# A change to a kernel

A Trainium2 kernel in raw Bass. Each change is traced through the code before it is run; then its result is given, and at the end why.

## The inputs

From the reference program:

~~~python
D_MODEL = 1024
BATCH = 1
SEQ = 1024
DEPTH = 1
CHUNK = 64
MIX_WIDTH = D_MODEL
CONV_WIDTH = MIX_WIDTH // 2
CONV_KERNEL = 31
HGRN_WIDTH = MIX_WIDTH - CONV_WIDTH
HGRN_HEAD_DIM = 128
HGRN_HEADS = HGRN_WIDTH // HGRN_HEAD_DIM
IN_WIDTH = 2 * CONV_WIDTH + 4 * HGRN_WIDTH
D_FF = -(-8 * D_MODEL // (3 * 256)) * 256
N_MOD = 6
EPS = 1e-6
kernel_name = "hymba_conformer_hgrn2_adaln_block"
_drawn_inputs = setup_inputs
def setup_inputs(seed: int = 0) -> dict:
    key = jax.random.key(seed)
    ks = jax.random.split(key, 20)
    nrm = lambda k, shape, s: jax.random.normal(k, shape, jnp.float32) * s
    gain = lambda k, shape: 1.0 + nrm(k, shape, 0.05)
    return {
        "x": nrm(ks[0], (BATCH, SEQ, D_MODEL), 1.0),
        "c": nrm(ks[1], (BATCH, D_MODEL), 1.0),
        "w_ada": nrm(ks[2], (DEPTH, D_MODEL, N_MOD * D_MODEL), D_MODEL ** -0.5),
        "b_ada": nrm(ks[3], (DEPTH, N_MOD * D_MODEL), 0.02),
        "g_pre_mix": gain(ks[4], (DEPTH, D_MODEL)),
        "g_post_mix": gain(ks[5], (DEPTH, D_MODEL)),
        "w_in": nrm(ks[6], (DEPTH, D_MODEL, IN_WIDTH), D_MODEL ** -0.5),
        "conv_w": nrm(ks[7], (DEPTH, CONV_KERNEL, CONV_WIDTH), CONV_KERNEL ** -0.5),
        "conv_b": nrm(ks[8], (DEPTH, CONV_WIDTH), 0.02),
        "conv_ln_g": gain(ks[9], (DEPTH, CONV_WIDTH)),
        "conv_ln_b": nrm(ks[10], (DEPTH, CONV_WIDTH), 0.02),
        "hgrn_lower_bounds": nrm(ks[11], (DEPTH, HGRN_WIDTH), 0.1),
        "hgrn_norm_g": gain(ks[12], (DEPTH, HGRN_HEAD_DIM)),
        "w_out": nrm(ks[13], (DEPTH, MIX_WIDTH, D_MODEL), MIX_WIDTH ** -0.5),
        "g_pre_ffn": gain(ks[14], (DEPTH, D_MODEL)),
        "g_post_ffn": gain(ks[15], (DEPTH, D_MODEL)),
        "w_ffn_in": nrm(ks[16], (DEPTH, D_MODEL, 2 * D_FF), D_MODEL ** -0.5),
        "w_ffn_out": nrm(ks[17], (DEPTH, D_FF, D_MODEL), D_FF ** -0.5),
    }
def setup_inputs(seed=0):
    import zlib
    import numpy as np
    out = dict(_drawn_inputs(seed))
    spreads = {}
    factors = {'conv_b': 6.503, 'conv_ln_g': 2.985, 'conv_ln_b': 8.0, 'hgrn_norm_g': 3.073}
    for name, (base, spread) in spreads.items():
        noise = np.random.default_rng([zlib.crc32(name.encode()), seed]).standard_normal(out[name].shape)
        drawn = base * np.exp(spread * noise) if base else spread * noise
        out[name] = __import__('jax').numpy.asarray(drawn.astype(out[name].dtype))
    for name, factor in factors.items():
        out[name] = (out[name] * factor).astype(out[name].dtype)
    return out
~~~

## The kernel

This version passes the check below. Parts that the changes do not touch are left out, as marked.

~~~python
from contextlib import ExitStack
import concourse.bass as bass
from concourse import mybir
F32 = mybir.dt.float32
F32R = mybir.dt.float32r
BF16 = mybir.dt.bfloat16
I32 = mybir.dt.int32
ALU = mybir.AluOpType
ACT = mybir.ActivationFunctionType
AX_X = mybir.AxisListType.X
ds = bass.ds
P = 128
D = 1024
S = 1024
KT = D // P
TT = S // P
HALF = 512
# ... lines 18 to 20 left out
TAPS = 31
# ... lines 22 to 26 left out
EPS = 1e-6
HALVES = [1, 2, 4, 8, 16, 32, 64]
RAW = 2
WS = 3
N_IN = 6 * 4
N_OUT = KT
ROW_C, ROW_BADA, ROW_GPRE1, ROWS_FIRST, ROW_GPOST1, ROW_GPRE2, ROW_GPOST2 = 0, 8, 56, 64, 64, 72, 80
ROW_CB, ROW_LNG, ROW_LNB, ROW_LB, ROW_NG, ROWS = 88, 92, 96, 100, 104, 105
CONV_KINDS = (("gate", 4), ("val", 0), ("i", 16), ("f", 12), ("q", 8))
CHUNKS = [(kind, t, base + t) for t in range(4) for kind, base in CONV_KINDS] + [("og", t, 20 + t) for t in range(4)]
SLOTS = ["VT", "VT", "DIAG", "DIAG"] + ["S"] * 7 + ["KDT", "KDT", "C", "C", "O", "O", "OT", "OT"]
# ... lines 38 to 42 left out
U_AT = 16
OUT_HIGH = 5
ADA_RING = 2
# ... lines 46 to 56 stand in the diff
F0 = N_IN + N_OUT
PLAIN = [("G", 0), ("U", 0), ("G", 1), ("U", 1)]
# ... lines 59 to 65 left out
OPERAND = [A11, A12, S3, S4, S1, A22, S2]
# ... lines 67 to 93 left out
class Tally:
    def __init__(self, eng, sem):
        self.eng, self.sem, self.n = eng, sem, 0
    def done(self, instruction):
        instruction.then_inc(self.sem, 1)
        self.n += 1
    def wait(self, behind=0):
        self.eng.wait_ge(self.sem, self.n - behind)
# ... lines 102 to 113 left out
    return sum(SLOTS[m] in kinds for m in range(n))
A_HEAD = slot_count(ACT_SLOTS, len(SLOTS))
D_HEAD = len(SLOTS) - A_HEAD
def build(nc, t_in, out):
# ... lines 118 to 126 left out
    with ctx:
        def sem(name):
            return ctx.enter_context(nc.semaphore(name))
# ... lines 130 to 135 left out
        def keep(name, shape, dt=F32):
            return ctx.enter_context(nc.sbuf_tensor(name, shape, dt))
        ident = keep("ident", [P, P])
        ones = keep("ones", [P, P])
        masks, rows_a = group([("masks", [P, len(HALVES), P // 2], F32), ("rows_a", [ROWS, P], F32)])
        ring_m_r, = group([("ring_m_r", [P, HALF], F32R)])
        ring_m = keep("ring_m", [P, HALF])
        keep("ring_m_rest", [P, P // 2])
        rows_b = keep("rows_b", [TAPS * CT, P])
        vec = keep("vec", [P, ROWS])
# ... lines 146 to 152 stand in the diff
        one_less_lb = keep("one_less_lb", [P, HEADS])
        ss = keep("ss", [P, 4, TT])
        rs = keep("rs", [P, 4, TT])
        ggb_r, = group([("ggb_r", [P, D], F32R)])
        ggb = keep("ggb", [P, D])
        scale_bias = keep("scale_bias", [P, KT])
# ... lines 159 to 161 left out
        w_hi = keep("w_hi", [P, WS, D], F32R)
        w_lo = keep("w_lo", [P, WS, D], F32R)
        ha_hi = keep("ha_hi", [P, 4, S], F32R)
        ha_lo = keep("ha_lo", [P, 4, S], F32R)
        hb_hi = keep("hb_hi", [P, 4, S], F32R)
        hb_lo = keep("hb_lo", [P, 4, S], F32R)
        x0, ada0 = group([("x0", [P, TT, D], F32), ("ada0", [P, KT + SHIFT_TILES, D], F32)])
        qk, f, tt, vt, v, pmat, kdt, state, on, ot, y4, og, ada, sg, u, masks_late, keys, late_taps, late_next = group([
# ... lines 170 to 172 left out
            ("ada", [P, 2, D], F32), ("sg", [P, S], F32), ("u", [P, S + TAPS - 1], F32),
            ("masks_late", [P, len(HALVES), P // 2], F32), ("keys", [P, 2, HALF], F32), ("late_taps", [P, S], F32), ("late_next", [P, 2, S], F32)])
        ln_sum_, ln_sum_sq, ln_sq = sg, u[:, 0:S], ada
        _, ada_late, cond = group([("before_ada_late", [P, 2 * (N_OUT - WS) + TT + 6, D], F32),
# ... lines 177 to 183 stand in the diff
        _, early_full = group([("before_early_full", [P, 2 * (N_OUT - WS) + TT + 6, D], F32),
                               ("early_full", [P, 2, 4, HALF], F32)])
# ... lines 186 to 189 left out
        _, t_lo_f, _, gate = group([("before_t_lo_f", [P, TT + 2 + 6, D], F32), ("t_lo_f", [P, 3, 4, HALF], F32),
# ... lines 191 to 193 left out
        pair = [ctx.enter_context(nc.psum_tensor(f"pair{i}", [P, S], F32)) for i in range(4)]
        def bank(i):
            return pair[i // 2][:, (i % 2) * HALF:(i % 2 + 1) * HALF]
# ... lines 197 to 201 left out
        vec_ready = sem("vec_ready")
        cond_ready = sem("cond_ready")
        x_loaded = [sem(f"x_loaded{i}") for i in range(TT)]
        x1_loaded = [sem(f"x1_loaded{i}") for i in range(4)]
        tile_loaded = [sem(f"tile_loaded{i}") for i in range(KT)]
# ... lines 207 to 223 stand in the diff
        ss_ready = sem("ss_ready")
        xs_ready = sem("xs_ready")
# ... lines 226 to 229 left out
        h_ready = sem("h_ready")
        raw_loaded = [sem(f"raw_loaded{i}") for i in range(RAW)]
        w_split = sem("w_split")
        w_used = sem("w_used")
        hi_done = sem("hi_done")
        chunk_evac = sem("chunk_evac")
        u_evac = sem("u_evac")
# ... lines 237 to 256 left out
        tap_done = sem("tap_done")
# ... lines 258 to 260 left out
        act_self = sem("act_self")
        dve_self = sem("dve_self")
        pool_self = sem("pool_self")
# ... lines 264 to 305 left out
        def bank_freed(t, n):
            if SLOTS[n] in ACT_SLOTS:
                return act_slots, A_HEAD * t + slot_count(ACT_SLOTS, n) + 1
# ... lines 309 to 314 stand in the diff
            return ada0[:, KT + kt if kt < SHIFT_TILES else kt - SHIFT_TILES, :]
        def slot_done(t, n):
# ... lines 317 to 319 left out
        def chunk_freed(g):
            kind, t, _ = CHUNKS[g]
            if kind == "val":
                return u_evac, t + 1
            return chunk_evac, sum(k != "val" for k, _, _ in CHUNKS[:g + 1])
# ... lines 325 to 339 left out
        def backwards(src, first):
            return at(src, first + P - 1, [[P, 4], [-1, P]])
# ... lines 342 to 384 left out
        def out_pair(i):
            return pair[i + 2 if i < 2 else i % 2]
        def modulated(call, g):
            return full_act if g % 2 else full_ready, 8 * (call - 1) + g // 2 + 1
        def modulated_to(g):
# ... lines 390 to 396 stand in the diff
                eng.wait_ge(s_, n)
            eng.sem_inc(passed, 1)
        block = ctx.enter_context(nc.Block())
        @block.sync
        def _(sp):
# ... lines 402 to 421 left out
            def load_scale(kt):
                sp.dma_start(ada0[:, kt, :], w_ada_d[:, KT + kt, :]).then_inc(tile_loaded[kt], 16)
            def load_shift(kt):
                if kt >= SHIFT_TILES:
                    sp.wait_ge(scale_summed, kt - SHIFT_TILES + 1)
                sp.dma_start(shift_tile(kt), w_ada_d[:, kt, :]).then_inc(shift_loaded[kt], 16)
            def load_first(g, q):
                base, rows = CHUNKS[g][2], slice(4 * q, 4 * q + 4)
                sp.dma_start(first_raw[:, g, q * HALF:(q + 1) * HALF].rearrange("p (kt c) -> p kt c", kt=4),
                             w_in_d[:, rows, base * P:(base + 1) * P]).then_inc(first_raw_loaded[2 * g + q], 16)
            def load_x(i):
# ... lines 433 to 458 stand in the diff
                if 0 < g < N_IN + WS - 4:
# ... lines 460 to 478 left out
            sp.wait_ge(tap_done, HEADS * TAP_STEPS)
# ... lines 480 to 492 left out
            def load_half(e, k):
                base = e * P + (D_FF if k[0] == "b" else 0)
                rows = slice(0, 4) if k[1] == "0" else slice(4, 8)
# ... lines 496 to 564 left out
        def _(pool):
# ... lines 566 to 593 left out
            def split(j, loads, free, to=None, after_ring=False):
                apart(pool, (raw_loaded[j % RAW], loads), *([(w_used, free)] if free is not None else []),
                      *([(ring_free, 1)] if after_ring else []))
                hi, lo = to if to is not None else (w_hi[:, j % WS, :], w_lo[:, j % WS, :])
# ... lines 598 to 620 left out
            def mix_head(t):
                pool.wait_ge(act_slots, A_HEAD * (t + 1))
                pool.wait_ge(*chunk_freed(20 + t))
# ... lines 624 to 626 left out
            def split_first(g, q):
# ... lines 628 to 630 left out
                me.wait()
                for cols in QUARTERS[2 * q:2 * q + 2]:
                    i_ = pool.tensor_tensor(w_lo[:, g, cols], first_raw[:, g, cols], w_hi[:, g, cols], ALU.subtract)
                i_.then_inc(w_split if q else first_split, 1)
            mask_late()
# ... lines 636 to 646 stand in the diff
                if g > 20:
# ... lines 648 to 658 left out
            def split_plain(g):
                apart(pool, (raw_loaded[g % RAW], raw_count(g)))
                if g >= F0 + WS:
                    pool.wait_ge(w_used, g - WS + 1)
# ... lines 663 to 666 left out
                me.wait()
                pool.tensor_tensor(w_lo[:, g % WS, :], src, w_hi[:, g % WS, :], ALU.subtract).then_inc(w_split, 1)
# ... lines 669 to 781 left out
            for n, i in enumerate(LAST[:-2]):
                pool.wait_ge(tail_read, TT + n + 1)
                pool.wait_ge(x1_back[i // 2], 16)
                pool.tensor_tensor(x1[:, i, :], x1[:, i, :], last_tmp[:, n % 2, :], ALU.add).then_inc(tail_done, 1)
        @block.scalar
        def _(act):
            me = Tally(act, act_self)
            def root_mean_square(src, junk, col, which, count):
                me.done(act.activation(junk, src, ACT.Square, accum_out=ss[:, which, col:col + 1]))
                me.wait()
                return act.activation(rs[:, which, col:col + 1], ss[:, which, col:col + 1], ACT.Sqrt,
                                      scale=1.0 / count, bias=EPS)
            a = lambda t, n: t.rearrange("l (r c) -> (l r) c", c=P)
            act.dma_start(rows_a[ROW_C:ROW_C + KT, :], a(t_in["c"], KT)).then_inc(first_loaded, 16)
            act.dma_start(rows_a[ROW_BADA:ROW_BADA + 48, :], a(t_in["b_ada"], 48)).then_inc(first_loaded, 16)
            act.dma_start(rows_a[ROW_GPRE1:ROW_GPRE1 + KT, :], a(t_in["g_pre_mix"], KT)).then_inc(first_loaded, 16)
# ... lines 798 to 801 left out
                act.dma_start(rows_a[row:row + n, :], a(t_in[name], n)).then_inc(vec_loaded, 16)
# ... lines 803 to 808 stand in the diff
                    kt, half = turn_group(g)
                    if g % 2:
                        act.wait_ge(turned, 16 * call + g + 1)
                        if g > 1:
                            act.wait_ge(h_ready, 16 * call + g - 1)
                        act.activation(full(g), bank(4 * call + g % 4), ACT.Identity, scale=gs[:, call, kt:kt + 1],
                                       bias=mod[:, 24 * call + kt:24 * call + kt + 1]).then_inc(full_act, 1)
                    act.wait_ge(*modulated(call, g))
                    dst = (ha_hi if kt < 4 else hb_hi)[:, kt % 4, half * HALF:(half + 1) * HALF]
                    act.activation(dst, full(g), ACT.Copy).then_inc(hi_ready, 1)
            def squares(tiles):
                for i in tiles:
                    act.wait_ge(x_loaded[i], 16)
                    root_mean_square(x0[:, i, :], w_hi[:, 2, :], i, 0, D).then_inc(ss_ready, 1)
            def full_and_high(g):
# ... lines 824 to 852 stand in the diff
            act.preload_act_table_set("sigmoid_and_others")
            def high(g):
                act.wait_ge(raw_loaded[g % RAW], raw_count(g))
                act.wait_ge(w_used, g - WS + 1)
                act.activation(w_hi[:, g % WS, :], raw[:, g % RAW, :], ACT.Copy).then_inc(hi_done, 1)
            def evacuate(g):
                kind, t, _ = CHUNKS[g]
                src = pair[g % 2][:, :]
# ... lines 861 to 875 stand in the diff
                elif kind == "f":
                    if t:
                        act.wait_ge(*slot_done(t - 1, KDT_LAST))
                        act.wait_ge(level, 8 * t)
                    me.done(act.activation(f[:, :], src, ACT.Sigmoid))
                    act.activation(qk[:, 1, :], src, ACT.Sigmoid, scale=-1.0).then_inc(chunk_evac, 1)
                    me.wait()
                    act.activation(f[:, :], f[:, :], ACT.Identity, scale=one_less_lb[:, t:t + 1],
                                   bias=lb_tmp[:, 2, t:t + 1]).then_inc(fk_ready, 1)
                    act.wait_ge(*chunk_freed(g))
                    act.activation(qk[:, 1, :], qk[:, 1, :], ACT.Copy, scale=one_less_lb[:, t:t + 1]
                                   ).then_inc(fk_ready, 1)
                elif kind == "q":
                    if t:
                        act.wait_ge(*slot_done(t - 1, O_LAST))
                    act.activation(qk[:, 0, :], src, ACT.Silu).then_inc(chunk_evac, 1)
                else:
                    if t:
                        act.wait_ge(mix_ready, t)
                    act.activation(og[:, :], src, ACT.Silu).then_inc(chunk_evac, 1)
# ... lines 896 to 899 left out
            def act_slot(t, n):
# ... lines 901 to 928 left out
                elif SLOTS[n] == "OT":
                    act.wait_ge(*slot_done(t, n))
                    act.activation(ot[:, t, half * HALF:(half + 1) * HALF], src, ACT.Copy,
                                   scale=vec[:, ROW_NG:ROW_NG + 1]).then_inc(act_slots, 1)
# ... lines 933 to 943 left out
            def evacuate_y(t):
                act.wait_ge(tap_done, TAP_STEPS * (t + 1))
                by = vec[:, ROW_CB + t:ROW_CB + t + 1]
                act.activation(y4[:, t, 0:HALF], bank(4), ACT.Identity, bias=by)
                act.activation(backwards(y4[:, t, :], HALF), bank(5).rearrange("p (i n) -> p i n", n=P), ACT.Identity,
                               bias=by).then_inc(y_evac, 1)
# ... lines 950 to 954 left out
            def late_products(t, some):
                for n in some:
                    j = LATE_TAPS[n]
                    if n == 0 and t:
                        act.wait_ge(tap_done, TAP_STEPS * t)
# ... lines 960 to 964 left out
                    act.activation(dst, u[:, j:j + S], ACT.Copy, scale=tap_weight(j, t)).then_inc(late_product, 1)
            def ln_step(piece):
# ... lines 967 to 974 left out
                if piece == 28:
                    act.wait_ge(ln_pe, 2)
                    act.activation(pair[2][:, :], pair[2][:, :], ACT.Ln, scale=1.0 / (CT * P), bias=EPS).then_inc(ln_act, 1)
# ... lines 978 to 989 stand in the diff
                    c, k = divmod(piece, KT)
                    g = 5 * period + c
                    if k == 0:
                        evacuate(g - 1)
# ... lines 994 to 1011 left out
            def swish(t):
                act.wait_ge(ln_dve, CT + t + 1)
                act.activation(y4[:, t, :], y4[:, t, :], ACT.Silu, scale=vec[:, ROW_LNG + t:ROW_LNG + t + 1],
                               bias=vec[:, ROW_LNB + t:ROW_LNB + t + 1]).then_inc(ln_act, 1)
# ... lines 1016 to 1161 left out
            act.activation(pair[1][:, :], w_hi_f[:, 0, :], ACT.Copy).then_inc(gg_copied, 1)
# ... lines 1163 to 1166 left out
        def _(dve):
            me = Tally(dve, dve_self)
            dve.wait_ge(vec_turned, 1)
            dve.tensor_copy(vec[:, 0:ROWS_FIRST], bank(7)[:, 0:ROWS_FIRST]).then_inc(vec_ready, 1)
            dve.wait_ge(vec_ready, 1)
            me.done(dve.tensor_scalar(scale_bias[:, :], vec[:, ROW_BADA + KT:ROW_BADA + 2 * KT], 1.0, None, ALU.add))
            def other_vectors():
                dve.wait_ge(vec_turned, 2)
                me.done(dve.tensor_copy(vec[:, ROWS_FIRST:ROWS], bank(3)[:, ROWS_FIRST:ROWS]))
                me.done(dve.tensor_copy(conv_w_col[:, :], bank(3)[:, P:P + TAPS * CT]))
                me.wait()
# ... lines 1178 to 1184 stand in the diff
                me.wait()
                me.done(dve.tensor_tensor(lb_tmp[:, 2, :], lb_tmp[:, 3, :], lb_tmp[:, 3, :], ALU.subtract))
                me.wait()
                dve.tensor_scalar(one_less_lb[:, :], lb_tmp[:, 2, :], -1.0, 1.0, ALU.mult, ALU.add).then_inc(vec_ready, 1)
            def normalise(dst, src, col, which):
                me.done(dve.reciprocal(rs[:, which, col:col + 1], rs[:, which, col:col + 1]))
                me.wait()
                return dve.tensor_scalar(dst, src, rs[:, which, col:col + 1], None, ALU.mult)
            def scale(kt):
                dve.wait_ge(tile_loaded[kt], 16)
# ... lines 1195 to 1227 stand in the diff
                cols = slice(half * HALF, (half + 1) * HALF)
# ... lines 1229 to 1240 stand in the diff
                dve.tensor_tensor(w_lo[:, 1, cols], first_raw[:, 1, cols], w_hi[:, 1, cols], ALU.subtract
                                  ).then_inc(first_low, 1)
            def normalise_x(i):
                dve.wait_ge(ss_ready, i + 1)
                normalise(x0[:, i, :], x0[:, i, :], i, 0).then_inc(xs_ready, 1)
# ... lines 1246 to 1291 stand in the diff
                    dve.wait_ge(hi_ready, 16 * call + g + 1)
                    cols = slice(half * HALF, (half + 1) * HALF)
                    hi = (ha_hi if kt < 4 else hb_hi)[:, kt % 4, cols]
                    dve.tensor_tensor((ha_lo if kt < 4 else hb_lo)[:, kt % 4, cols], full(g), hi,
                                      ALU.subtract).then_inc(h_ready, 1)
                for g in groups:
                    kt, half = turn_group(g)
                    if g % 2 == 0:
                        dve.wait_ge(turned, 16 * call + g + 1)
                        if g >= 2:
                            dve.wait_ge(h_ready, 16 * call + g - 1)
                        dve.tensor_scalar(full(g), bank(4 * call + g % 4), gs[:, call, kt:kt + 1],
                                          mod[:, 24 * call + kt:24 * call + kt + 1], ALU.mult, ALU.add
                                          ).then_inc(full_ready, 1)
# ... lines 1306 to 1323 stand in the diff
                                  val[:, HALF:S].rearrange("p (i n) -> p i n", n=P), ALU.mult).then_inc(u_evac, 1)
            def tap(n):
                t, m = divmod(n, TAP_STEPS)
# ... lines 1327 to 1330 left out
                else:
                    dve.wait_ge(tap_done, n - 1)
                if m < TAP_STEPS - 2:
                    i_ = dve.scalar_tensor_tensor(out=dst, in0=tap_of(j + 1, h), scalar=tap_weight(j + 1, t), in1=dst,
                                                  op0=ALU.mult, op1=ALU.add)
                else:
                    dve.wait_ge(late_added, LATE_SUMS * (t + 1))
                    i_ = dve.tensor_tensor(dst, dst, late_taps[:, h * HALF:(h + 1) * HALF], ALU.add)
# ... lines 1339 to 1345 stand in the diff
                else:
                    length = U_AT if period < 4 else 12
                    if period == 0 or piece >= length:
                        return
                    done = TAPS_FIRST[period - 1]
                    rest = TAP_STEPS - done
                    early, of = (3 * rest // 7, 5) if period < 4 else (rest // 2, 3)
# ... lines 1353 to 1360 left out
            def extend_queries(half):
                blocks, first_t = HALF // (2 * half), HALF // half
                queries = at(qk[:, 0, :], half, [[HALF - half, 2], [2 * half, blocks], [1, half]])
                by = at(t_of(half), 0, [[first_t + 1, 2], [2, blocks], [0, half]])
                return dve.tensor_tensor(queries, queries, by, ALU.mult)
            def extend_keys(half):
                blocks, first_t = HALF // (2 * half), HALF // half
                left = at(qk[:, 1, :], 0, [[HALF + half, 2], [2 * half, blocks], [1, half]])
                by = at(t_of(half), 1, [[first_t - 1, 2], [2, blocks], [0, half]])
# ... lines 1370 to 1427 left out
            def centre(t):
                dve.scalar_tensor_tensor(out=y4[:, t, :], in0=pair[2][:, :], scalar=-1.0 / (CT * P), in1=y4[:, t, :],
                                         op0=ALU.mult, op1=ALU.add).then_inc(ln_dve, 1)
# ... lines 1431 to 1447 left out
            def split_head(n):
                kt = OUT_K[n]
                dve.wait_ge(hb_free, 1)
                dve.wait_ge(mix_ready, n + 1)
# ... lines 1452 to 1469 stand in the diff
                        dve_slot(period - 1, n)
# ... lines 1471 to 1474 left out
                    if period == 4 and piece == 18:
# ... lines 1476 to 1478 left out
                        me.wait()
# ... lines 1480 to 1484 left out
            def mix_low(n, src):
                kt = OUT_K[n]
                hi, lo = (ha_hi, ha_lo) if kt < 4 else (hb_hi, hb_lo)
                dve.wait_ge(mix_hi, n - 2)
                dve.tensor_tensor(lo[:, kt % 4, :], src, hi[:, kt % 4, :], ALU.subtract).then_inc(mix_lo, 1)
# ... lines 1490 to 1716 left out
        def _(pe):
# ... lines 1718 to 1721 left out
            def turn_tiles(call, src, groups):
                for g in groups:
# ... lines 1724 to 1726 left out
                    for i in range(4):
                        tile = 4 * half + i
                        pe.wait_ge(xs_ready, TT * call + tile + 1)
                        i_ = pe.transpose(bank(4 * call + g % 4)[:, i * P:(i + 1) * P],
                                          src[:, tile % src.shape[1], kt * P:(kt + 1) * P], ident[:, :])
# ... lines 1732 to 1739 stand in the diff
                                      ident[:, :])
                i_.then_inc(turned, 1)
            def project_group(g):
                kt, half = GROUPS[g]
                cols = slice(half * HALF, (half + 1) * HALF)
                w = slice(kt * P, (kt + 1) * P)
                hi, lo = (ha_hi, ha_lo) if kt < 4 else (hb_hi, hb_lo)
                pe.wait_ge(h_ready, g + 1)
                for n in range(2):
                    if kt == 0:
                        pe.wait_ge(first_low if n else first_split, 1)
                    if kt == 4:
                        pe.wait_ge(w_split, n + 1)
                    for s_, (a, b) in enumerate([(w_hi, hi), (w_hi, lo), (w_lo, hi)]):
                        i_ = pe.matmul(pair[n][:, cols], a[:, n, w], b[:, kt % 4, cols], start=kt == 0 and s_ == 0,
# ... lines 1755 to 1778 stand in the diff
                for s_, (w, x) in enumerate(steps):
                    for half in range(2):
                        cols = slice(half * HALF, (half + 1) * HALF)
                        i_ = pe.matmul(dst[:, cols], w, x[:, cols], start=first and s_ == 0, stop=last and s_ == 2)
                return i_
            def project(dst, slot):
                for kt in range(KT):
                    hi, lo = (ha_hi, ha_lo) if kt < 4 else (hb_hi, hb_lo)
# ... lines 1787 to 1805 stand in the diff
                turns = range(4 * half, 4 * half + 4)
                if len(SLOTS) * t + n >= 2:
                    pe.wait_ge(*(bank_freed(t, n - 2) if n >= 2 else bank_freed(t - 1, n + len(SLOTS) - 2)))
                kind = SLOTS[n]
                cols = lambda i: slice(i * P, (i + 1) * P)
                if kind == "VT":
                    pe.wait_ge(*chunk_freed(5 * t + 2))
                    for i in turns:
                        i_ = pe.transpose(dst[:, cols(i % 4)], vt[:, cols(i)], ident[:, :])
                elif kind == "DIAG":
                    pe.wait_ge(fk_ready, 2 * t + 2)
                    pe.wait_ge(*chunk_freed(5 * t + 4))
# ... lines 1818 to 1859 left out
            for period in range(5):
                for piece in range(0 if period else 16, 40 if period < 4 else 32):
# ... lines 1862 to 1866 left out
                        continue
# ... lines 1868 to 1875 stand in the diff
                    hi, lo = (ha_hi, ha_lo) if kt < 4 else (hb_hi, hb_lo)
                    i_ = split_product(pair[g % 2], g % WS, slice(kt * P, (kt + 1) * P), hi[:, kt % 4, :],
                                       lo[:, kt % 4, :], n == 0, n == KT - 1)
                    if n == KT - 1:
                        i_.then_inc(w_used, 1)
# ... lines 1881 to 1892 left out
            def out_tile(i, steps):
                tokens = slice(i * P, (i + 1) * P)
                for n in steps:
                    if i == (2 if n < WS else 0):
                        pe.wait_ge(w_split, N_IN + n + 1)
                        pe.wait_ge(mix_lo, n + 1)
                    kt = OUT_K[n]
                    hi, lo = (ha_hi, ha_lo) if kt < 4 else (hb_hi, hb_lo)
# ... lines 1901 to 2044 left out
def kernel(**inputs):
# ... lines 2046 to 2054 left out
    for name, shape in _SHAPES:
        a = np.ascontiguousarray(inputs[name])
        assert a.shape == shape, (name, a.shape)
# ... lines 2058 to 2064 stand in the diff
    build(nc, t_in, out)
    result = run_bass_kernel_spmd(nc, [arrays], core_ids=[0])
    return late_turns_backwards(result.results[0]["out"])
~~~

## The check

Each version is built for the chip and then run in the instruction-level simulator with its race detector on. The run must end, and the outputs must be finite and agree with the reference within bounds. A version can fail by a data race, a semaphore race, a deadlock, NaN or inf, wrong values, a read of memory that it has not written, or a refusal by the build. The simulator fills memory that was never written with NaN and refuses most reads of bytes that still belong to an earlier tile.

## Change 1, to the kernel above

~~~diff
--- before.py
+++ after.py
@@ -46,11 +46,14 @@
 ADA_ROWS = 3 * KT
 ADA_LATE = 4
 SHIFT_TILES = 5
-GROUPS = ([(kt, half) for half in range(2) for kt in range(5)] + [(kt, half) for kt in range(5, KT) for half in range(2)])
+EARLY = 3
+GROUPS = ([(kt, half) for half in range(2) for kt in range(EARLY)]
+          + [(kt, half) for kt in range(EARLY, KT) for half in range(2)])
+TURNED_SHIFTS = (1, 2, 3)
 LATE_TAPS = range(27, 31)
 LATE_SUMS = 2 * (len(LATE_TAPS) - 1)
 TAP_STEPS = 2 * (TAPS - len(LATE_TAPS))
-TAPS_FIRST = [30, 34, 35, 42]
+TAPS_FIRST = [42, 35, 35, 42]
 TAPS_EARLY = 11
 VEC_LOADS = 9
 LAST = [4, 5, 6, 7, 0, 1, 2, 3]
@@ -146,7 +149,7 @@
         conv_w_col = keep("conv_w_col", [P, TAPS * CT])
         mod = keep("mod", [P, 48])
         sums0 = keep("sums0", [P, 2, KT])
-        first_bias = keep("first_bias", [P, WS])
+        cond_col = keep("cond_col", [P, KT])
         gs = keep("gs", [P, 2, KT])
         gg = keep("gg", [P, 2, KT])
         lb_tmp = keep("lb_tmp", [P, 4, HEADS])
@@ -177,7 +180,6 @@
                                    ("ada_late", [P, ADA_LATE, D], F32), ("cond", [P, D], F32)])
         _, first_raw = group([("before_first_raw", [P, 24 * D + TAPS - 1 + len(HALVES) * P // 2], F32),
                               ("first_raw", [P, WS, D], F32)])
-        bias_sum = keys[:, :, 0:WS * P].rearrange("p s (g n) -> p s g n", g=WS)
         wo_hi, wo_lo, x1, xs, tail_tmp = group([
             ("wo_hi", [P, N_OUT - WS, D], F32R), ("wo_lo", [P, N_OUT - WS, D], F32R), ("x1", [P, TT, D], F32),
             ("xs", [P, 4, D], F32), ("tail_tmp", [P, 2, D], F32)])
@@ -207,17 +209,11 @@
         shift_loaded = [sem(f"shift_loaded{i}") for i in range(KT)]
         scale_summed = sem("scale_summed")
         shift_summed = sem("shift_summed")
-        shift_ready = sem("shift_ready")
+        shift_column = sem("shift_column")
         first_raw_loaded = [sem(f"first_raw_loaded{i}") for i in range(2 * WS)]
         first_split = sem("first_split")
         first_high = sem("first_high")
         first_low = sem("first_low")
-        first_used = sem("first_used")
-        bias_summed = sem("bias_summed")
-        bias_made = sem("bias_made")
-        bias_ready = sem("bias_ready")
-        again_hi = sem("again_hi")
-        again_ready = sem("again_ready")
         full0_ready = sem("full0_ready")
         mod0_ready = sem("mod0_ready")
         mod_ready = sem("mod_ready")
@@ -309,6 +305,8 @@
             return dve_slots, D_HEAD * t + n - slot_count(ACT_SLOTS, n) + 1
         def first_tile(kt, half):
             return x0[:, 4 * half:4 * half + 4, kt * P:(kt + 1) * P]
+        def column_bank(kt):
+            return bank(1 if kt == TURNED_SHIFTS[0] else 7)
         def turns_of(src):
             return src.rearrange("p (i n) -> p i n", n=P)
         def shift_tile(kt):
@@ -390,7 +388,7 @@
             kt = g % KT
             return early_full[:, kt // 4, kt % 4, :] if g < KT else quarter_sum(kt // 4)[:, kt % 4, :]
         def group_bank(g):
-            return bank(4 + g % 4)
+            return bank(4 + g % 3)
         passed = sem("passed")
         def apart(eng, *waits):
             for s_, n in waits:
@@ -433,26 +431,27 @@
                 sp.dma_start(x0[:, i, :], x_d[:, i, :]).then_inc(x_loaded[i], 16)
             sp.dma_start(cond[:, :], t_in["c"].to_broadcast([P, D])).then_inc(c_loaded, 16)
             load_scale(0)
-            load_scale(1)
+            load_shift(0)
             for i in range(4):
                 load_x(i)
             load_first(0, 0)
             load_first(1, 0)
-            for kt in range(2, 6):
+            for kt in range(1, EARLY):
                 load_scale(kt)
+                load_shift(kt)
             for i in range(4, TT):
                 load_x(i)
-            load_first(0, 1)
-            load_first(1, 1)
-            load_scale(6)
-            load_scale(7)
+            for kt in range(EARLY, KT):
+                load_scale(kt)
+                load_shift(kt)
+                if kt == EARLY:
+                    load_first(0, 1)
+                    load_first(1, 1)
             load_first(2, 0)
             load_first(2, 1)
-            for kt in range(KT):
-                load_shift(kt)
             load_chunk(WS)
             load_chunk(WS + 1)
-            sp.wait_ge(shift_ready, 1)
+            sp.wait_ge(h_ready, 16)
             for n in range(ADA_RING):
                 load_ada(n)
             for g in range(N_IN):
@@ -636,11 +635,10 @@
             split_first(0, 0)
             for g in range(2):
                 split_first(g, 1)
-            pool.wait_ge(ss_ready, TT)
             for q in range(2):
                 split_first(2, q)
             low(WS)
-            pool.wait_ge(again_ready, KT)
+            pool.wait_ge(h_ready, 16)
             me.wait()
             pool.memset(pmat[:, :, :], 0.0).then_inc(p_clear, 1)
             for g in range(2, N_IN):
@@ -803,6 +801,8 @@
             act.dma_start(rows_b[:, :], t_in["conv_w"].rearrange("l j (t c) -> (l j t) c", c=P)).then_inc(vec_loaded, 16)
             act.wait_ge(c_loaded, 16)
             act.activation(cond[:, :], cond[:, :], ACT.Silu).then_inc(cond_ready, 1)
+            act.wait_ge(vec_ready, 1)
+            act.activation(cond_col[:, :], vec[:, ROW_C:ROW_C + KT], ACT.Silu).then_inc(cond_ready, 1)
             act.preload_act_table_set("sqrt_and_others")
             def hi_parts(call, full, groups):
                 for g in groups:
@@ -824,29 +824,20 @@
                 kt, half = GROUPS[g]
                 act.wait_ge(turned, g + 1)
                 act.wait_ge(mod0_ready, kt + 1)
-                act.activation(first_tile(kt, half), turns_of(group_bank(g)), ACT.Copy, scale=gs[:, 0, kt:kt + 1]
-                               ).then_inc(full0_ready, 1)
+                act.activation(first_tile(kt, half), turns_of(group_bank(g)), ACT.Identity, scale=gs[:, 0, kt:kt + 1],
+                               bias=mod[:, kt:kt + 1]).then_inc(full0_ready, 1)
                 act.wait_ge(full0_ready, g + 1)
                 dst = (ha_hi if kt < 4 else hb_hi)[:, kt % 4, half * HALF:(half + 1) * HALF]
                 act.activation(turns_of(dst), first_tile(kt, half), ACT.Copy).then_inc(hi_ready, 1)
-            def shifted_high(kt):
-                act.wait_ge(shift_ready, 1)
-                if kt < KT - 1:
-                    act.wait_ge(first_used, kt + 1)
-                else:
-                    act.wait_ge(w_used, WS)
-                dst = (ha_hi if kt < 4 else hb_hi)[:, kt % 4, :]
-                act.activation(turns_of(dst), x0[:, :, kt * P:(kt + 1) * P], ACT.Identity, bias=mod[:, kt:kt + 1]
-                               ).then_inc(again_hi, 1)
             squares(range(4))
             act.wait_ge(first_raw_loaded[2], 16)
             act.activation(w_hi[:, 1, HALF_COLUMNS[0]], first_raw[:, 1, HALF_COLUMNS[0]], ACT.Copy).then_inc(first_high, 1)
-            for g in range(3):
-                full_and_high(g)
-            squares(range(4, 6))
-            full_and_high(3)
-            squares(range(6, TT))
-            for g in range(4, 16):
+            full_and_high(0)
+            full_and_high(1)
+            squares(range(4, 5))
+            full_and_high(2)
+            squares(range(5, TT))
+            for g in range(EARLY, 16):
                 full_and_high(g)
             act.wait_ge(vec_ready, 2)
             act.activation(lb_tmp[:, 1, :], lb_tmp[:, 0, :], ACT.Exp).then_inc(cond_ready, 1)
@@ -861,15 +852,12 @@
                 if kind == "val":
                     return
                 act.wait_ge(w_used, g + 1)
-                if g == 0:
-                    act.wait_ge(bias_ready, 1)
-                    act.activation(sg[:, :], src, ACT.Sigmoid, bias=first_bias[:, 0:1]).then_inc(chunk_evac, 1)
-                elif kind == "gate":
-                    act.wait_ge(u_evac, t)
+                if kind == "gate":
+                    if t:
+                        act.wait_ge(u_evac, t)
                     act.activation(sg[:, :], src, ACT.Sigmoid).then_inc(chunk_evac, 1)
                 elif g == 2:
-                    act.wait_ge(again_ready, KT)
-                    act.activation(vt[:, :], pair[3][:, :], ACT.Identity, bias=first_bias[:, 2:3]).then_inc(chunk_evac, 1)
+                    act.activation(vt[:, :], pair[3][:, :], ACT.Copy).then_inc(chunk_evac, 1)
                 elif kind == "i":
                     act.wait_ge(*slot_done(t - 1, VT_LAST))
                     act.activation(vt[:, :], src, ACT.Copy).then_inc(chunk_evac, 1)
@@ -978,12 +966,9 @@
                     act.wait_ge(ln_act, CT + 1)
                     act.activation(pair[2][:, :], pair[2][:, :], ACT.Exp, scale=-0.5).then_inc(ln_act, 1)
                     act.preload_act_table_set("silu_and_others")
+            act.wait_ge(h_ready, 16)
+            evacuate(0)
             high(WS)
-            for kt in range(4):
-                shifted_high(kt)
-            evacuate(0)
-            for kt in range(4, KT):
-                shifted_high(kt)
             act.wait_ge(vec_ready, 3)
             for period in range(5):
                 for piece in range(0 if period else 16, 40 if period < 4 else 32):
@@ -1178,7 +1163,7 @@
                 lbv = vec[:, ROW_LB:ROW_LB + HEADS]
                 dve.tensor_tensor(lb_tmp[:, 0, :], lbv, lbv, ALU.subtract).then_inc(vec_ready, 1)
             def lower_bounds():
-                dve.wait_ge(cond_ready, 2)
+                dve.wait_ge(cond_ready, 3)
                 me.done(dve.reciprocal(lb_tmp[:, 2, :], lb_tmp[:, 1, :]))
                 me.wait()
                 me.done(dve.tensor_tensor(lb_tmp[:, 3, :], lb_tmp[:, 1, :], lb_tmp[:, 2, :], ALU.mult))
@@ -1195,33 +1180,25 @@
                 src = ada0[:, kt, :]
                 dve.scalar_tensor_tensor(out=src, in0=src, scalar=1.0, in1=cond[:, :], op0=ALU.mult, op1=ALU.mult,
                                          accum_out=sums0[:, 0, kt:kt + 1]).then_inc(scale_summed, 1)
-            def gain(kt):
-                dve.wait_ge(scale_summed, kt + 1)
-                dve.scalar_tensor_tensor(out=gs[:, 0, kt:kt + 1], in0=sums0[:, 0, kt:kt + 1],
-                                         scalar=scale_bias[:, kt:kt + 1], in1=vec[:, ROW_GPRE1 + kt:ROW_GPRE1 + kt + 1],
-                                         op0=ALU.add, op1=ALU.mult).then_inc(mod0_ready, 1)
             def shift(kt):
                 dve.wait_ge(shift_loaded[kt], 16)
                 src = shift_tile(kt)
                 dve.scalar_tensor_tensor(out=src, in0=src, scalar=1.0, in1=cond[:, :], op0=ALU.mult, op1=ALU.mult,
                                          accum_out=sums0[:, 1, kt:kt + 1]).then_inc(shift_summed, 1)
-            def first_biases():
-                dve.wait_ge(shift_summed, KT)
-                dve.tensor_tensor(mod[:, 0:KT], sums0[:, 1, :], vec[:, ROW_BADA:ROW_BADA + KT], ALU.add
-                                  ).then_inc(shift_ready, 1)
-                dve.wait_ge(shift_ready, 1)
-                dve.wait_ge(w_split, WS)
-                for kt in range(KT):
-                    src, dst = first_raw[:, :, kt * P:(kt + 1) * P], bias_sum[:, kt % 2, :, :]
-                    if kt < 2:
-                        me.done(dve.tensor_scalar(dst, src, mod[:, kt:kt + 1], None, ALU.mult))
-                    else:
-                        me.wait(behind=1)
-                        me.done(dve.scalar_tensor_tensor(out=dst, in0=src, scalar=mod[:, kt:kt + 1], in1=dst, op0=ALU.mult,
-                                                         op1=ALU.add))
-                me.wait()
-                dve.tensor_tensor(bias_sum[:, 0, :, :], bias_sum[:, 0, :, :], bias_sum[:, 1, :, :], ALU.add
-                                  ).then_inc(bias_summed, 1)
+            def scale_shift(kt):
+                dve.wait_ge(scale_summed, kt + 1)
+                dve.scalar_tensor_tensor(out=gs[:, 0, kt:kt + 1], in0=sums0[:, 0, kt:kt + 1],
+                                         scalar=scale_bias[:, kt:kt + 1], in1=vec[:, ROW_GPRE1 + kt:ROW_GPRE1 + kt + 1],
+                                         op0=ALU.add, op1=ALU.mult)
+                turned_here = sum(n <= kt for n in TURNED_SHIFTS)
+                if kt in TURNED_SHIFTS:
+                    dve.wait_ge(shift_column, turned_here)
+                    src = column_bank(kt)[:, kt:kt + 1]
+                else:
+                    dve.wait_ge(shift_summed, kt + 1 - turned_here)
+                    src = sums0[:, 1, kt:kt + 1]
+                dve.tensor_tensor(mod[:, kt:kt + 1], src, vec[:, ROW_BADA + kt:ROW_BADA + kt + 1], ALU.add
+                                  ).then_inc(mod0_ready, 1)
             def low_half(g):
                 kt, half = GROUPS[g]
                 dve.wait_ge(hi_ready, g + 1)
@@ -1229,12 +1206,6 @@
                 hi, lo = (ha_hi, ha_lo) if kt < 4 else (hb_hi, hb_lo)
                 dve.tensor_tensor(turns_of(lo[:, kt % 4, cols]), first_tile(kt, half), turns_of(hi[:, kt % 4, cols]),
                                   ALU.subtract).then_inc(h_ready, 1)
-            def shifted_low(kt):
-                hi, lo = (ha_hi, ha_lo) if kt < 4 else (hb_hi, hb_lo)
-                dve.wait_ge(again_hi, kt + 1)
-                dve.scalar_tensor_tensor(out=turns_of(lo[:, kt % 4, :]), in0=x0[:, :, kt * P:(kt + 1) * P],
-                                         scalar=mod[:, kt:kt + 1], in1=turns_of(hi[:, kt % 4, :]), op0=ALU.add,
-                                         op1=ALU.subtract).then_inc(again_ready, 1)
             def first_low_part():
                 dve.wait_ge(first_high, 1)
                 cols = HALF_COLUMNS[0]
@@ -1246,46 +1217,39 @@
             dve.wait_ge(consts_ready, 2)
             dve.wait_ge(cond_ready, 1)
             scale(0)
-            scale(1)
-            gain(0)
-            gain(1)
+            shift(0)
+            scale_shift(0)
             for i in range(4):
                 normalise_x(i)
             first_low_part()
+            scale(1)
+            low_half(0)
+            scale_shift(1)
             scale(2)
-            gain(2)
-            low_half(0)
-            scale(3)
             low_half(1)
-            gain(3)
+            scale_shift(2)
             other_vectors()
             low_half(2)
+            for i in range(4, TT):
+                normalise_x(i)
+            scale(3)
+            low_half(3)
+            scale_shift(3)
+            low_half(4)
             scale(4)
-            gain(4)
-            normalise_x(4)
-            normalise_x(5)
-            low_half(3)
-            scale(5)
-            gain(5)
-            normalise_x(6)
-            normalise_x(7)
-            low_half(4)
-            scale(6)
-            gain(6)
             low_half(5)
-            low_half(6)
-            scale(7)
-            gain(7)
-            low_half(7)
-            for g in range(8, 16):
-                low_half(g)
-                shift(g - 8)
-            first_biases()
-            shifted_low(0)
+            shift(4)
+            scale_shift(4)
+            for kt in range(3, KT):
+                low_half(2 * kt)
+                if kt + 2 < KT:
+                    scale(kt + 2)
+                low_half(2 * kt + 1)
+                if kt + 2 < KT:
+                    shift(kt + 2)
+                    scale_shift(kt + 2)
             dve.memset(u[:, 0:TAPS - 1], 0.0)
-            dve.wait_ge(bias_made, 1)
-            dve.tensor_copy(first_bias[:, :], bank(4)[:, 0:WS]).then_inc(bias_ready, 1)
-            shifted_low(1)
+            lower_bounds()
             def modulate(call, full, groups):
                 def lo(g):
                     kt, half = turn_group(g)
@@ -1306,18 +1270,11 @@
                     if g > groups[0]:
                         lo(g - 1)
                 lo(groups[-1])
-            def gated_first():
-                dve.wait_ge(*chunk_freed(0))
-                dve.wait_ge(w_used, 2)
-                val, by = pair[1], first_bias[:, 1:2]
-                dve.scalar_tensor_tensor(out=u[:, TAPS - 1:TAPS - 1 + HALF], in0=val[:, 0:HALF], scalar=by, in1=sg[:, 0:HALF],
-                                         op0=ALU.add, op1=ALU.mult)
-                dve.scalar_tensor_tensor(out=backwards(u[:, :], TAPS - 1 + HALF), in0=turns_of(val[:, HALF:S]), scalar=by,
-                                         in1=turns_of(sg[:, HALF:S]), op0=ALU.add, op1=ALU.mult).then_inc(u_evac, 1)
             def gated(t):
                 dve.wait_ge(*chunk_freed(5 * t))
                 dve.wait_ge(w_used, 5 * t + 2)
-                dve.wait_ge(tap_done, TAP_STEPS * t)
+                if t:
+                    dve.wait_ge(tap_done, TAP_STEPS * t)
                 val = pair[(5 * t + 1) % 2]
                 dve.tensor_tensor(u[:, TAPS - 1:TAPS - 1 + HALF], sg[:, 0:HALF], val[:, 0:HALF], ALU.mult)
                 dve.tensor_tensor(backwards(u[:, :], TAPS - 1 + HALF), sg[:, HALF:S].rearrange("p (i n) -> p i n", n=P),
@@ -1339,7 +1296,7 @@
                 i_.then_inc(tap_done, 1)
             def taps(period, piece):
                 if period < 4 and piece > U_AT:
-                    early, per = TAPS_EARLY, TAPS_FIRST[period]
+                    early, per = (TAPS_EARLY, TAPS_FIRST[period]) if period else (18, TAPS_FIRST[0])
                     a, b = (min(x, 10) * early // 10 + max(x - 10, 0) * (per - early) // 13
                             for x in (piece - U_AT - 1, piece - U_AT))
                     base = TAP_STEPS * period
@@ -1452,18 +1409,12 @@
                 me.done(dve.tensor_copy(hb_hi[:, kt % 4, :], ot[:, n, :]))
                 me.wait()
                 dve.tensor_tensor(hb_lo[:, kt % 4, :], ot[:, n, :], hb_hi[:, kt % 4, :], ALU.subtract).then_inc(mix_lo, 1)
-            gated_first()
-            for kt in range(2, 4):
-                shifted_low(kt)
-            lower_bounds()
-            for kt in range(4, KT):
-                shifted_low(kt)
             for period in range(5):
                 if period == 1:
                     dve.wait_ge(consts_ready, 3)
                     dve.wait_ge(p_clear, 1)
                 for piece in range(0 if period else 16, 40 if period < 4 else 32):
-                    if 0 < period < 4 and piece == U_AT:
+                    if period < 4 and piece == U_AT:
                         gated(period)
                     taps(period, piece)
                     for n in slots_at(period, piece):
@@ -1732,8 +1683,8 @@
                     i_.then_inc(turned, 1)
             def turn_x(g):
                 kt, half = GROUPS[g]
-                if g >= 4:
-                    pe.wait_ge(full0_ready, g - 3)
+                if g >= 3:
+                    pe.wait_ge(full0_ready, g - 2)
                 for i in range(4):
                     pe.wait_ge(xs_ready, 4 * half + i + 1)
                     i_ = pe.transpose(group_bank(g)[:, i * P:(i + 1) * P], x0[:, 4 * half + i, kt * P:(kt + 1) * P],
@@ -1755,24 +1706,35 @@
                                        stop=kt == KT - 1 and s_ == 2)
                     if g == 2 * KT - 1:
                         i_.then_inc(w_used, 1)
-            for g in range(4):
+            def shift_by_columns(kt):
+                pe.wait_ge(cond_ready, 2)
+                pe.wait_ge(shift_loaded[kt], 16)
+                if kt == TURNED_SHIFTS[2]:
+                    pe.wait_ge(mod0_ready, TURNED_SHIFTS[1] + 1)
+                for k in range(KT):
+                    i_ = pe.matmul(column_bank(kt)[:, kt:kt + 1], shift_tile(kt)[:, k * P:(k + 1) * P], cond_col[:, k:k + 1],
+                                   start=k == 0, stop=k == KT - 1)
+                i_.then_inc(shift_column, 1)
+            for g in range(3):
                 turn_x(g)
             pe.wait_ge(vec_loaded, 16 * VEC_LOADS)
             pe.wait_ge(vec_ready, 1)
             pe.transpose(bank(3)[:, 0:ROWS], rows_a[:, :], ident[0:ROWS, 0:ROWS])
             pe.transpose(bank(3)[:, P:P + TAPS * CT], rows_b[:, :], ident[0:TAPS * CT, 0:TAPS * CT]).then_inc(vec_turned, 1)
+            shift_by_columns(1)
             project_group(0)
-            turn_x(4)
-            for g in range(1, 4):
-                project_group(g)
-            for g in range(5, 8):
+            shift_by_columns(2)
+            project_group(1)
+            project_group(2)
+            for g in range(3, 6):
                 turn_x(g)
-            for g in range(4, 16):
-                if g == 5:
+            shift_by_columns(3)
+            for g in range(3, 16):
+                if g == 3:
                     pe.wait_ge(vec_ready, 2)
                 project_group(g)
-                if g + 4 < 16:
-                    turn_x(g + 4)
+                if g + 3 < 16:
+                    turn_x(g + 3)
             def split_product(dst, slot, w_cols, x_hi, x_lo, first, last):
                 wh, wl = w_hi[:, slot, w_cols], w_lo[:, slot, w_cols]
                 steps = [(wh, x_hi), (wh, x_lo), (wl, x_hi)]
@@ -1787,19 +1749,13 @@
                     i_ = split_product(dst, slot, slice(kt * P, (kt + 1) * P), hi[:, kt % 4, :], lo[:, kt % 4, :],
                                        kt == 0, kt == KT - 1)
                 return i_
-            def first_columns():
-                pe.wait_ge(bias_summed, 1)
-                for g in range(WS):
-                    i_ = pe.matmul(bank(4)[:, g:g + 1], bias_sum[:, 0, g, :], ones[:, 0:1], start=True, stop=True)
-                i_.then_inc(bias_made, 1)
             def project_first():
                 pe.wait_ge(w_split, WS)
                 for kt in range(KT):
                     hi, lo = (ha_hi, ha_lo) if kt < 4 else (hb_hi, hb_lo)
-                    split_product(pair[3], 2, slice(kt * P, (kt + 1) * P), hi[:, kt % 4, :], lo[:, kt % 4, :],
-                                  kt == 0, kt == KT - 1).then_inc(first_used if kt < KT - 1 else w_used, 1)
-                    if kt == 4:
-                        first_columns()
+                    i_ = split_product(pair[3], 2, slice(kt * P, (kt + 1) * P), hi[:, kt % 4, :], lo[:, kt % 4, :],
+                                       kt == 0, kt == KT - 1)
+                i_.then_inc(w_used, 1)
             def pe_slot(t, n):
                 half = [m for m in range(len(SLOTS)) if SLOTS[m] == SLOTS[n]].index(n)
                 dst = slot_bank(t, n)
@@ -1868,8 +1824,6 @@
                     if kt == 0:
                         pe.wait_ge(w_split, g + 1)
                         pe.wait_ge(*chunk_freed(g - 2))
-                    if g == WS:
-                        pe.wait_ge(again_ready, kt + 1)
                     n = kt
                     if g == N_IN - 1:
                         kt = (kt + 4) % KT
@@ -2058,7 +2012,11 @@
         if name == "x":
             a = late_turns_backwards(a)
         if name == "w_ada":
-            a = np.ascontiguousarray(a.transpose(0, 2, 1))
+            rows = a[0]
+            a = np.array(a.transpose(0, 2, 1))
+            for n in TURNED_SHIFTS:
+                block = rows[:, n * P:(n + 1) * P].reshape(KT, P, P)
+                a[0, n * P:(n + 1) * P, :] = block.transpose(1, 0, 2).reshape(P, D)
         arrays[f"in_{name}"] = a
         t_in[name] = nc.dram_tensor(f"in_{name}", a.shape, mybir.dt.from_np(a.dtype), kind="ExternalInput").ap()
     out = nc.dram_tensor("out", (1, S, D), F32, kind="ExternalOutput").ap()
~~~

### Trace

1. Hunks in order.
 - Constants: `EARLY = 3`, new `GROUPS`, `TURNED_SHIFTS`, `TAPS_FIRST`.
 - Tensors: `first_bias` and `bias_sum` go, `cond_col` [P, 8] arrives.
 - Semaphores: `shift_column` in; `shift_ready`, `first_used`, the bias and `again_` ones out.
 - `column_bank` gives bank 1 or 7; `group_bank` gives 4, 5, 6.
 - SP: shift loads interleaved with scale loads; `load_ada` waits `h_ready` 16.
 - Pool: `pool.wait_ge(ss_ready, TT)` removed; `h_ready` 16 replaces `again_ready`.
 - ACT: `cond_col` Silu, bias in `full_and_high`, squares regrouped, `shifted_high` gone, plain evacuations.
 - DVE: `scale_shift`, new order, `gated(0)`, `lower_bounds` earlier, tap schedule.
 - PE: `shift_by_columns`, depth-3 turning, `project_first` with one increment.
 - Host: shift blocks 1 to 3 of `w_ada` repacked.

2. Group indices. `GROUPS` is (0,0),(1,0),(2,0),(0,1),(1,1),(2,1),(3,0),(3,1),... so `low_half(2 * kt)` for kt = 3 is g = 6 = (3,0), and kt = 7 gives 14 and 15. All sixteen `low_half` calls appear in ascending order: 0, 1, 2, 3, 4, 5, then 6 to 15. The `hi_ready` counts fit.

3. Shift arithmetic. The repack puts `w[k*P+p, n*P+c]` at row `n*P+p`, column `k*P+c`. The matmul contracts p against `cond_col[p, k]`, which is Silu of `c[k*P+p]`, and k accumulates with `start=k == 0`. Output partition c, column kt: the wanted sum. `np.array(a.transpose(...))` may keep a non-C memory order; logical values are right, and the runner's treatment of strides is not printed.

4. Counts. `shift_summed` is raised for kt = 0, 4, 5, 6, 7; the waits are 1, 2, 3, 4, 5. `shift_column` waits are 1, 2, 3. `cond_ready` now reaches 3, matching `lower_bounds`. `mod0_ready` rises once per kt; the unsignalled `gs` write precedes it on the FIFO DVE.

5. Does the start deadlock? PE turns groups 0 to 2 after `xs_ready` 4, then column 1 after `cond_ready` 2, which ACT gives after `vec_ready` 1. DVE reaches `low_half(0)` with `hi_ready` 1, then `scale_shift(1)` with column 1. PE `project_group(0)` needs `h_ready` 1, `first_split` and `first_low`; all come earlier. Column 2 follows, then `scale_shift(2)`, `full_and_high(2)`, `low_half(2)`. Squares 5 to 7 follow on ACT, so DVE normalises 4 to 7. PE turns 3 to 5 with `full0_ready` 1 to 3, and column 3 waits `mod0_ready` 3, already reached. `scale_shift(3)` proceeds. The last groups find `mod0_ready` 8 after `scale_shift(7)`, issued at loop kt = 5. No cycle.

6. PSUM banks. Column 1 is in bank 1; its DVE read precedes `low_half(1)`, and `project_group(1)` waits `h_ready` 2, ahead of group 3, the first writer of bank 1 afterwards. Bank 7: the first vector copy is covered by `vec_ready` 1; column 3's `start` follows the read of column 2 by `mod0_ready` 3. Bank 3 is protected by the `vec_ready` 2 wait at g == 3. Banks 4 to 6 are reused after `full0_ready` g-2. `project_first` on pair 3 follows `h_ready` 16. All are ordered.

7. SP reuse of ada0: `load_shift(5)` into tile 0 waits `scale_summed` 1, shift 6 waits 2, shift 7 waits 3. Each protects the matching scale read and in-place write.

8. The removed Pool wait. `squares` calls `root_mean_square(x0[:, i, :], w_hi[:, 2, :], i, 0, D)`, so ACT writes all of `w_hi[:, 2, :]` as junk for every i from 0 to 7. Pool's `split_first(2, q)` produces `w_hi[:, 2, cols]`, which its own `tensor_tensor(w_lo[:, g, cols], first_raw[:, g, cols], w_hi[:, g, cols], ...)` reads. What puts ACT's square of tile 7 before Pool's write now?

9. Try the load chain. Slot 2's data come from `load_first(2, 0)`, issued by SP after `load_shift(7)`, whose strongest wait is `scale_summed` 7-5+1 = 3. That count is met by `scale(2)` on DVE. DVE runs `scale(2)` after `normalise_x(0..3)`, hence after `ss_ready` 4 only. `low_half(1)`, `scale_shift(2)`, `low_half(2)` and `normalise_x(4..7)` come after `scale(2)`. The count that would imply `ss_ready` 8 is 4, from `scale(3)`, and SP does not wait for it. Squares of tiles 4 to 7 remain outside this chain.

10. Try Pool's earlier work. `split_first(0, 0)`, `(0, 1)` and `(1, 1)` consume `load_first` data issued without any wait on the squares. `first_split` and `w_split` are raised by Pool, not waited for. Lines 628 to 630 are left out; the printed call site held the only visible `ss_ready` wait, and it was deleted. DMA issue order after the x loads proves nothing about the squares: x arriving does not mean ACT has squared it.

11. Consequence: ACT writes of `w_hi[:, 2, :]` for i = 4..7 and Pool writes of the same bytes are unordered, as are Pool's read of that high part and the junk writes. Even where timing separates them, no semaphore relation does. A late square would also corrupt the weights that `project_first` uses.

12. Remaining places. `gated(0)` waits `chunk_freed(0)` and `w_used` 2: g = 15 raises `w_used` for n = 0 and 1, so pair 1 is complete. `evacuate(2)` waits `w_used` 3, raised once by `project_first`. `load_ada` and the `pmat` memset wait `h_ready` 16, after the last x0 readings in `low_half(15)`. The first-raw alias under late products loses the former `w_split` gate on DVE; its exact offsets and pieces are left out, so nothing rests on it.

13. Weighing: arithmetic, counts and banks hold. The fault is the junk target of the squares shared with Pool's slot 2 split after the `ss_ready` wait went; the `scale_summed` chain stops one scale short. The race detector is expected to report this early; wrong values are only possible on some timings.

Verdict before the run: it fails with a data race (chance of passing: 17 in 100).

### Result

The version failed with a data race.

~~~text
RaceCondition: Single-core race (core 0)
WRITE(w_hi) without proper synchronization with prior op WRITE(w_hi) which is Activation instruction #36, but this WRITE is only synchronized with Activation instructions through #25.
Prior Instruction I-2162 : ACT Activation wait:S[x_loaded7]>=16 out=[dt.float32r@w_hi_set+2048:[[3072, 128], [1, 1024]], dt.float32@ss_set+7:[[32, 128], [1, 1]]] in=[dt.float32@x0_set+7168:[[8192, 128], [1, 1024]], 0, 1, 0] func=ActivationFunctionType.Square  update:S[act_self]++1
Current Instruction I-810 :  PL TensorCopy wait:S[first_raw_loaded4]>=16 out=[dt.float32r@w_hi_set+2048:[[3072, 128], [1, 256]]] in=[dt.float32@first_raw_set+2048:[[3072, 128], [1, 256]]]  update:S[pool_self]++1
~~~

## Trying a fix

Steps 8 to 11 found this. I-2162 is ACT's square of tile 7, Activation #36; I-810 is Pool's 256-column copy into slot 2, ordered only through #25. The deleted `ss_ready` wait must return before `split_first(2, q)`, the first Pool write there.

~~~diff
--- before.py
+++ after.py
@@ -636,4 +636,5 @@
             for g in range(2):
                 split_first(g, 1)
+            pool.wait_ge(ss_ready, TT)
             for q in range(2):
                 split_first(2, q)
~~~

Each `ss_ready` increment follows its junk write, so count 8 orders all eight before Pool's split. No deadlock is expected: the squares need only groups 0 to 2 and Pool's slots 0 and 1, split earlier. Remaining risks are the `first_raw` alias against late products, whose lines are partly left out, and the memory order of `np.array(a.transpose(0, 2, 1))`. Neither shows a definite fault, so passing is more likely. Chance of passing: 80 in 100.

The patched version passed the check.

The run confirms that restoring the wait is enough for the check; the patched version was not run on a chip. It cures the fault and gives up only the overlap of Pool's slot 2 split with the squares. The forecast overstates what the squares need of Pool's splits: by `pe.wait_ge(first_low if n else first_split, 1)` that is only `first_split`, while ACT and DVE make the early part of slot 1.

## Why change 1 failed

Two engines' writes to the same bytes need a semaphore between them. The race detector applies that rule here, and the architecture page of the Trainium skill likewise calls unsynced concurrent access to the same memory a real hazard. Before the change, `pool.wait_ge(ss_ready, TT)` supplied the order. On a chip the result could be wrong: a late Square would overwrite weights used by `project_first`. How often that would happen was not run.

The trace in hindsight. The trace's verdict was right. Steps 8 to 10 decided it and hold: the junk target, the deleted wait, and a `scale_summed` chain that stops at 3 where 4 would be needed.

Step 10 rested partly on left-out lines of `split_first`; the message settles that they hold no sufficient wait. The doubt in step 3 about the memory order of `np.array`, and the one in step 12 about the `first_raw` alias, are settled for the simulator by the patched version, which has both unchanged and passed.

To carry over. When a change deletes a wait that seems to concern only statistics, look for scratch outputs of the awaited instructions that share bytes with later data, and follow each remaining semaphore chain to the exact count that would cover the last scratch write.
